# A change to a kernel

A Trainium2 kernel in Tile. Each change is traced through the code before it is run; then its result is given, and at the end why.

## The inputs

From the reference program:

~~~python
D_MODEL = 1024
BATCH = 1
SEQ = 256
DEPTH = 1
CHUNK = 64
Q_BLOCK = 128
HEAD_DIM = 64
D_MIX = D_MODEL
SB_HEADS = 8
SB_WIDTH = SB_HEADS * HEAD_DIM
RW_WIDTH = D_MIX - SB_WIDTH
RW_HEADS = RW_WIDTH // HEAD_DIM
DECAY_LORA = 64
AAA_LORA = 64
GATE_LORA = 128
RW_PROJ = 3 * RW_WIDTH + DECAY_LORA + AAA_LORA + GATE_LORA
PROJ_WIDTH = 3 * SB_WIDTH + RW_PROJ
D_FF = 2816
FFN_HALF = 0.5
RMS_EPS = 1e-6
LNX_EPS = 64e-5
GRID_W = 64
CTX_LEN = 256
EPS = 1e-6
N_HEADS = 8
HEAD_DIM_2 = D_MODEL // 16
QK_W = N_HEADS * 2 * HEAD_DIM_2
V_W = N_HEADS * 2 * HEAD_DIM_2
ATTN_SCALE = HEAD_DIM_2 ** -0.5
ROT_FREQS = HEAD_DIM_2 // 4
ROPE_BASE = 10000.0
LAMBDA_STD = 0.1
F_GROUPS = 4
F_GROUP_DIM = D_MODEL // 8
F_W = F_GROUPS * F_GROUP_DIM
Q_OFF = 0
K_OFF = Q_OFF + QK_W
V_OFF = K_OFF + QK_W
F_OFF = V_OFF + V_W
GA_OFF = F_OFF + F_W
GF_OFF = GA_OFF + D_MODEL
PROJ_W = GF_OFF + D_MODEL
N_GROUPS = 4
EXPERTS_PER_GROUP = 4
N_EXPERTS = N_GROUPS * EXPERTS_PER_GROUP
def setup_inputs(seed=0):
    out = dict(first_inputs(seed))
    for name, value in second_inputs(seed + 1).items():
        if name != "x":
            out[name + "_2"] = value
    return out
def setup_inputs(seed=0):
    import zlib
    import numpy as np
    out = dict(_drawn_inputs(seed))
    spreads = {}
    factors = {'sb_q_norm': 3.624,
     'sb_k_norm': 3.914,
     'rw_w2': 5.597,
     'rw_a0': 3.681,
     'rw_k_k': 4.615,
     'rw_k_a': 3.308,
     'rw_ln_w': 3.91,
     'rw_ln_b': 8.0,
     'norm_ffn2': 3.319,
     'b_mod_2': 3.524,
     'norm1_g_2': 8.0,
     'norm2_g_2': 6.545,
     'lam_q1_2': 64.0,
     'lam_k1_2': 64.0,
     'lam_q2_2': 5.192,
     'lam_k2_2': 4.702,
     'subln_g_2': 8.0,
     'b_router_group_2': 8.0,
     'b_router_expert_2': 8.0,
     'final_g_2': 8.106}
    for name, (base, spread) in spreads.items():
        noise = np.random.default_rng([zlib.crc32(name.encode()), seed]).standard_normal(out[name].shape)
        drawn = base * np.exp(spread * noise) if base else spread * noise
        out[name] = __import__('jax').numpy.asarray(drawn.astype(out[name].dtype))
    for name, factor in factors.items():
        out[name] = (out[name] * factor).astype(out[name].dtype)
    return out
~~~

## The kernel

This version passes the check below. Parts that the changes do not touch are left out, as marked.

~~~python
import itertools
import math
from contextlib import ExitStack
import numpy as np
import concourse.bass as bass
import concourse.tile as tile
from concourse import mybir
F32 = mybir.dt.float32
F32R = mybir.dt.float32r
I32 = mybir.dt.int32
AF = mybir.ActivationFunctionType
OP = mybir.AluOpType
AX = mybir.AxisListType
PSUM = bass.MemoryType.PSUM
T, D, FF = 256, 1024, 2816
EPS = 1e-6
KAP = math.exp(-0.5)
BIG = 1024.0
LAM_INIT = 0.8 - 0.6 * math.exp(0.0)
VEC = {}
_n = 0
for _k, _w in (("n1", 8), ("nm", 8), ("n2", 8), ("g1n", 8), ("g2n", 8), ("sbq", 1), ("sbk", 1),
# ... lines 23 to 26 left out
NV = _n
def constants():
# ... lines 29 to 64 left out
    for cc in (c1, c):
        off, parts, o = {}, [], 0
        for k, v in cc.items():
            v = np.asarray(v, np.float32)
            off[k] = (o, v.shape[1])
            o += v.shape[1]
            parts.append(v)
        out.append((np.ascontiguousarray(np.concatenate(parts, 1)), off))
    return out
(CST1, OFF1), (CST2, OFF2) = constants()
CFG = dict(
    w={"c": 21.4, "z": 6.45, "t": 3.54, "x": 0.93, "u": 0.77, "p": 1.74, "q": 5.56, "e": 7, "a": 3.58,
       "v": 0.58, "o": 2.14, "g": 16.23, "m0": 0.93, "m": 4.02, "ss": 1.8, "prep": 20, "nt": 27.85, "c2": 1.01,
       "od": 1.94, "gp": 8.5, "gb": 1.04, "vx": 0.63, "vu": 0.93, "ot": 2.37, "lo": 0.49, "lm": 1.64,
       "xv": 0.31, "tf": 3.04},
    hp=100, hot={"r": 100, "c": 50, "w": 100, "a": 50},
    nm=17, m1=4,
    order=("sssssssssssssssssssssssssssssssssrrssssPrrrrrrrsrrrrrVrrrrrrrrrrrvvvvvvvvvvvvrvrvrvrvGarvrvvrvarrvrr"
           "rrrrrabbrrrrrrrbmCWrrrrmmaammabbbamaababbabrrmmambbrrarrmmarrbrampmbbpppaambmpppppaabbcwwwwbmwwwwbmw"
           "wwwmmmmccwwwwrrmmcccwwCwWmmcrrccccrrmccrrrrrcmmcmmccrgggrmmrrrmcrrccccrrgrrccrrcmrrrrcmcgwrrcGcrrrcr"
           "ccrcrcgrmccrcccgccccwwccccccccccccwwwwwwwwwwwwwwwwwww"),
    raw=4, hi=3, fp=1, f0=(1, 0), mi=13, ri=5, hn=(9, 11),
    ffn={"4": 16, "2": 11, "1": 2, "m": 12},
    mid={"r4": 9, "r2": 6, "r1": 7, "rm": 16, "v4": 3, "s4": 6, "sm": 6, "gm": 4, "m2": 2, "mm": 2, "pm": 4, "cm": 4, "c1": 2},
    blk={"4": 9, "2": 5, "1": 7, "m": 25}, att={"4": 6, "2": 9},
    moe={"4": 4, "xe": 2, "oh": 2, "h": 3, "1": 2, "m": 16}, raws=(5, 4, 4))
class Stop(Exception):
    pass
def body(tc, I, out, dbg=None, stop=None, R=None):
    nc = tc.nc
    es = ExitStack()
    with es:
        try:
            _body(tc, nc, es, I, out, dbg or {}, stop, dict(CFG, **(R or {})))
        except Stop:
            pass
def _body(tc, nc, es, I, out, dbg, stop, R):
    pool = lambda name, bufs, **k: es.enter_context(tc.tile_pool(name=name, bufs=bufs, **k))
# ... lines 103 to 107 left out
    split = hs.enter_context(tc.tile_pool(name="split", bufs=1, reuse_waits="tile"))
    ph = ExitStack()
    es.enter_context(ph)
    PE, ACT, DVE, POOL = nc.tensor, nc.scalar, nc.vector, nc.gpsimd
    P = {"s": "", "tag": {"a": "s", "b": "s", "p": "r", "g": "r"}, "ps": 0, "n": 0, "n2": 0, "busy": False}
    gens, prio = {}, {}
    def phase(name):
        ph.close()
        P["pool"] = ph.enter_context(tc.tile_pool(name=name, bufs=1, reuse_waits="tile"))
        P["psum"] = ph.enter_context(tc.tile_pool(name="ps" + name, bufs=1, space=PSUM, reuse_waits="tile"))
        P["pairs"] = name == "mid"
        P["b"] = R[name]
        return P["pool"]
    def a4(name, dt=F32):
        return P["att"].tile([128, 1024], dt, name=name, tag="a4", bufs=R["att"]["4"])
    def a2(name, dt=F32):
        return P["att"].tile([128, 512], dt, name=name, tag="a2", bufs=R["att"]["2"])
    def alloc(kind, w, name, dt, tag=None):
        if kind == "2" and P.get("ffn2"):
            return a2(name, dt)
        t = (P["tag"].get(P["s"], P["s"]) if tag is None else tag) + kind
        if t not in P["b"]:
            t = kind
        return P["pool"].tile([128, w], dt, name=name, tag="k" + t, bufs=P["b"][t])
    def t4(name, dt=F32, tag=None):
        return alloc("4", 1024, name, dt, tag)
    def t2(name, dt=F32, tag=None):
        return alloc("2", 512, name, dt, tag)
    def t1(name, dt=F32, tag=None):
        return alloc("1", 256, name, dt, tag)
    def sm(name, w=16):
        assert w <= 32
        return alloc("m", 32, name, F32, None)[:, :w]
    def pa(name):
        t = pp.tile([128, 512], F32, name=name, tag="A", bufs=4)
        return t
    def pc(name, t):
        t = P["psum"].tile([128, 1024], F32, name=name, tag=t, bufs=1)
        return t
    def grab(keep=0):
        while len(P["free"]) <= keep:
            yield True
        return P["free"].pop()
    def pc2(name, t=None):
        if t is None:
            P["n2"] += 1
            t = "CD"[P["n2"] % 2]
        if P["pairs"]:
            t = pc(name, t)
            return [t[:, 0:512], t[:, 512:1024]]
        return [P["psum"].tile([128, 512], F32, name=name, tag=f"{t}{n}", bufs=1) for n in range(2)]
    def start(key, g, off=None):
        gens[key], prio[key] = g, None if off is None else tc.cur_priority + off
    def step(key, n=None):
        s0, p0 = P["s"], tc.cur_priority
        P["s"] = key
        if prio[key] is not None:
            tc.cur_priority = prio[key]
        run(gens[key], n)
        P["s"] = s0
        if prio[key] is not None:
            prio[key] = tc.cur_priority
            tc.cur_priority = p0
    def f32(ap):
        return ap.bitcast(F32)
    def dump(name, ap):
        if name in dbg:
            nc.gpsimd.dma_start(dbg[name], ap)
    def tables(name):
        tc.keep_in_program_order(ACT.preload_act_table_set(name + "_and_others"))
    def mark(name):
        if stop == name:
            raise Stop()
    mm = PE.matmul
    def mm3(o, l, r, first, last):
        mm(o, l[0], r[0], start=first, stop=False)
        mm(o, l[0], r[1], start=False, stop=False)
        mm(o, l[1], r[0], start=False, stop=last)
    nraw = [0]
    def raw_tile():
        return st.tile([128, 2048], F32, name="raw", tag="raw", bufs=R["raw"])
    def load_rows(src, k):
        n, i = R["raws"], nraw[0] % sum(R["raws"])
        if i < n[0]:
            raw = P["raw1"].tile([128, 2048], F32, name="rawa", tag="rawa", bufs=n[0])
        elif i < n[0] + n[1]:
            raw = raw_tile()
        else:
            raw = P["raw2"].tile([128, 2048], F32, name="rawb", tag="rawb", bufs=n[2])
        nraw[0] += 1
        nc.sync.dma_start(raw, src.rearrange("(p k) n -> p (k n)", k=k))
        return raw
    def load(src, nk, n, parts=1):
        raw = raw_tile()
        rv, sv = raw[:, :nk * n].rearrange("p (k n) -> p k n", k=nk), src.rearrange("(k p) n -> p k n", p=128)
        m = nk // parts
        for i in range(parts):
            nc.sync.dma_start(rv[:, m * i:m * i + m], sv[:, m * i:m * i + m])
        return raw
    def split_w(raw, i, sub=None, later=False):
        hi, lo = (split.tile([128, 1024], F32R, name=n, tag=n, bufs=R["hi"]) for n in ("hi", "lo"))
        r = raw[:, 1024 * i:1024 * i + 1024]
        with tc.high_priority(R["hp"] if P["ps"] else 1):
            ACT.activation(hi, r, AF.Copy)
            low = lambda: (sub or DVE).tensor_tensor(lo, r, f32(hi), op=OP.subtract)
            if not later:
                low()
        return hi, lo, low
    def picker(hl_, n):
        per = 1024 // n
        def w(k):
            s_ = slice(n * (k % per), n * (k % per) + n)
            return hl_[k // per][0][:, s_], hl_[k // per][1][:, s_]
        return w
    def chunk(src, nk, n):
        raw = load(src, nk, n)
        return picker([split_w(raw, i) for i in range(nk * n // 1024)], n)
    def cols(w, c0, n, k0=0, nk=8):
        return chunk(w[k0 * 128:(k0 + nk) * 128, c0:c0 + n], nk, n)
    def fm256(w, c0, h, l, nk=8, wk=None, ps=None):
        wk = wk() if wk else cols(w, c0, 256, 0, nk)
        ps = pa("pj") if ps is None else ps
        for f in range(2):
            for k in range(nk):
                wh, wl = wk(k)
                s_ = slice(128 * f, 128 * f + 128)
                mm3(ps[:, 256 * f:256 * f + 256], (wh[:, s_], wl[:, s_]), (h(k), l(k)), k == 0, k == nk - 1)
        return ps
# ... lines 236 to 240 left out
        ps = pa("pj")
# ... lines 242 to 250 left out
    def proj_tm_steps(w, c0, h, l, ps):
        for kh in range(2):
# ... lines 253 to 256 left out
            for k in range(4):
                K = 4 * kh + k
# ... lines 259 to 266 left out
    def wait(name):
        return -max(R["w"][name], 0.01)
    def follow(streams, order):
        late = []
        def advance(k):
            P["s"] = k
            p0, off = tc.cur_priority, R["hot"].get(k, 0)
            tc.cur_priority = p0 - off
            c = next(streams[k], None)
            tc.cur_priority += off
            return c is not True
        def retry():
            for k in dict.fromkeys(late):
                while k in late and advance(k):
                    late.remove(k)
        for k in order:
            if k.isupper():
                if k.lower() not in late:
                    advance(k.lower())
            elif k in late or not advance(k):
                late.append(k)
            elif late:
                retry()
# ... lines 290 to 298 left out
    def proj_tm(w, c0, h, l, ps, pre=None):
        for kh in range(2):
            wk = pre[kh]() if pre else cols(w, c0, 512, 4 * kh, 4)
            for k in range(4):
                K = 4 * kh + k
                wh, wl = wk(k)
                for b in range(2):
                    s = slice(128 * b, 128 * b + 128)
                    mm(ps[b], h(K)[:, s], wh, start=K == 0, stop=False)
                    mm(ps[b], h(K)[:, s], wl, start=False, stop=False)
                    mm(ps[b], l(K)[:, s], wh, start=False, stop=K == 7)
            yield
    def last3(wk, lh, ps, first, last):
        for b in range(len(ps)):
            for n in range(2):
                s_ = slice(512 * n, 512 * n + 512)
                for f in range(2):
                    wh, wl = wk(f)
                    mm3(ps[b][n], lh(f, b), (wh[:, s_], wl[:, s_]), first and f == 0, last and f == 1)
    def down256(w, j, lh, ps, first, last, by_block=False):
# ... lines 319 to 332 left out
    def yield_value(g):
        while True:
            try:
                next(g)
            except StopIteration as e:
                return e.value
    def run(g, n=None):
        k = 0
        while n is None or k < n:
            try:
                next(g)
            except StopIteration:
                return False
            k += 1
        return True
    c1 = cp.tile([128, CST1.shape[1]], F32, name="c1")
    vec = cp.tile([128, NV], F32, name="vec")
    C = lambda k: c1[:, OFF1[k][0]:OFF1[k][0] + OFF1[k][1]]
    V = lambda k, i=0, n=1: vec[:, VEC[k][0] + i:VEC[k][0] + i + n]
    x = []
    nc.sync.dma_start(vec, I["vecs"])
    for b in range(2):
        xb = cp.tile([128, D], F32, name=f"x{b}")
# ... lines 356 to 358 left out
    ones = cp.tile([128, 128], F32, name="ones")
    POOL.memset(ones, 1.0)
    ident = cp.tile([128, 128], F32, name="ident")
    POOL.affine_select(out=ident, in_=ones, pattern=[[1, 128]], compare_op=OP.is_equal, fill=0.0, base=0,
                       channel_multiplier=-1)
    H = [cp.tile([128, 1024], F32R, name=f"H{i}") for i in range(4)]
    K4 = [cp.tile([128, 1024], F32, name=f"K{i}") for i in range(4)]
    nhalf = cp.tile([128, 32], F32, name="nhalf")
    POOL.memset(nhalf, -0.5)
    nones = cp.tile([128, 128], F32, name="nones")
    POOL.memset(nones, -1.0)
    tt = DVE.tensor_tensor
    top, bot = slice(0, 64), slice(64, 128)
    halves = (top, bot)
    def rsqrt(o, ss, scale, eps, n):
        ms = sm("ms", n)
        DVE.tensor_scalar(ms, ss, scale, eps, op0=OP.mult, op1=OP.add)
        POOL.tensor_tensor(o, ms, nhalf[:, :n], op=OP.pow)
    def mean_square(o, xb, scratch):
        ss, ms = sm("ss", 2), sm("ms", 1)
        for n in range(2):
            s_ = slice(512 * n, 512 * n + 512)
            ACT.activation(scratch[:, s_], xb[:, s_], AF.Square, scale=1.0 / 32, accum_out=ss[:, n:n + 1])
        POOL.tensor_scalar(ms, ss[:, 0:1], EPS, ss[:, 1:2], op0=OP.add, op1=OP.add)
        POOL.tensor_tensor(o, ms, nhalf[:, :1], op=OP.pow)
    def normed(xs, name):
        res, rss = [], []
        for b in range(2):
            xn, rs = t4(name), sm("rs", 1)
            mean_square(rs, xs[b], xn)
            res.append(xn)
            rss.append(rs)
        for b in range(2):
            for n in range(2):
                s_ = slice(512 * n, 512 * n + 512)
                DVE.tensor_scalar(res[b][:, s_], xs[b][:, s_], rss[b], None, op0=OP.mult)
        return res
    def hl(name, tag=None):
        if tag == "H":
            h, l = H[0:2], H[2:4]
        else:
            h = [t4(name + "h", F32R, tag) for _ in range(2)]
            l = [t4(name + "l", F32R, tag) for _ in range(2)]
        v = lambda ts: (lambda k: ts[k // 4][:, 256 * (k % 4):256 * (k % 4) + 256])
        return v(h), v(l)
    def tslot(pss, k):
        return pss[(0, 2, 1, 3)[k % 4]][:, 256 * (k // 4):256 * (k // 4) + 256]
# ... lines 406 to 422 left out
    def split2(dh, dl, src):
        ACT.activation(dh, src, AF.Copy)
        tt(dl, src, f32(dh), op=OP.subtract)
# ... lines 426 to 429 left out
        part = lambda t, n: t[:, 512 * n:512 * n + 512]
        def square(b, n):
            ACT.activation(part(xn[b], n), part(xs[b], n), AF.Square, scale=1.0 / 32, accum_out=ss[b][:, n:n + 1])
        def rstd(b):
            ms = sm("ms", 1)
            POOL.tensor_scalar(ms, ss[b][:, 0:1], EPS, ss[b][:, 1:2], op0=OP.add, op1=OP.add)
            POOL.tensor_tensor(rs[b], ms, nhalf[:, :1], op=OP.pow)
        def scaled(b, n):
            DVE.tensor_scalar(part(xn[b], n), part(xs[b], n), rs[b], None, op0=OP.mult)
        def transposed(b):
            for k in range(8):
                PE.transpose(tslot(pss, k)[:, 128 * b:128 * b + 128], xn[b][:, 128 * k:128 * k + 128], ident)
        with tc.manual_schedule(engines={mybir.EngineType.Activation, mybir.EngineType.DVE, mybir.EngineType.Pool}):
# ... lines 443 to 464 left out
            def low(k):
                if bias is None:
                    DVE.scalar_tensor_tensor(l(k), tslot(pss, k), sc(k), f32(h(k)), op0=OP.mult, op1=OP.subtract)
                else:
                    tt(l(k), ts[k], f32(h(k)), op=OP.subtract)
# ... lines 470 to 486 left out
    def swiglu(xs, g, wg, wu, wd, pre=None):
# ... lines 488 to 495 left out
        acc = [pc2("acc") for _ in range(2)]
        nch = FF // 256
        pend = None
        def down(j, hT, order=False):
            s_ = lambda f, b: slice(256 * f + 128 * b, 256 * f + 128 * b + 128)
            down256(wd, j, lambda f, b: (hT[0][:, s_(f, b)], hT[1][:, s_(f, b)]), acc, j == 0, j == nch - 1, order)
# ... lines 502 to 517 left out
        def add(b, n):
            o = xs[b][:, 512 * n:512 * n + 512]
            DVE.scalar_tensor_tensor(o, acc[b][n], 0.5, o, op0=OP.mult, op1=OP.add)
        M["evac"] = add
        yield
    SC = cp.tile([128, 8, 32], F32, name="SC")
    def silu_c():
        POOL.memset(SC, 0.0)
        for r, nm in ((0, "c"), (1, "cc")):
            ACT.activation(SC[:, :, r], V(nm, 0, 8), AF.Silu)
    modF = cp.tile([128, 3, 4, 4, 2], F32, name="modF")
    sh2p, sc2p, n2p = (cp.tile([128, 8], F32, name=n) for n in ("sh2p", "sc2p", "n2p"))
# ... lines 530 to 534 left out
        tt(t, t, mrow[c], op=OP.add)
# ... lines 536 to 547 left out
    def mod_bcast(hl_, j):
        pg, q = pa("gbp"), slice(32 * j, 32 * j + 1)
        for n in range(2):
            mm(pg, onesr[q], hl_[n][q], start=n == 0, stop=n == 1, tile_position=(32 * j, 0))
        return pg
    w2i = I["w_in_2"]
    col = lambda t: (lambda k: t[:, k:k + 1])
    def modv(name, v, r, norm=None):
        t = cp.tile([128, 8], F32, name=name)
        src = modF[:, v // 2, :, 2 * (v % 2):2 * (v % 2) + 2, r].rearrange("p b j -> p j b")
        tv = t.rearrange("p (j b) -> p j b", j=2)
        if norm is None:
            DVE.tensor_copy(tv, src)
        else:
            DVE.tensor_scalar(tv, src, 1.0, None, op0=OP.add)
            tt(t, t, V(norm, 0, 8), op=OP.mult)
        mods[name] = t
    mod_src = lambda c, k: I["w_mod_2"][128 * k:128 * k + 128, 2048 * c:2048 * c + 2048]
    loaded, todo = {}, [(c, k) for c in range(3) for k in range(8)]
    def mod_load():
        c, k = todo.pop(0)
        loaded[c, k] = [(a4 if "att" in P else t4)("wm") for _ in range(2)]
        for n in range(2):
            nc.sync.dma_start(loaded[c, k][n], mod_src(c, k)[:, 1024 * n:1024 * n + 1024])
    def modulation():
        mrs = [cp.tile([128, 512], F32, name=f"modr{i}") for i in range(2)]
        for c in range(3):
            mr = mrs[c % 2]
            for kh in range(2):
                ps = pa("modp")
                for k in range(4 * kh, 4 * kh + 4):
                    wm = loaded.pop((c, k), None)
                    if wm is None:
                        todo.remove((c, k))
                        raw = st.tile([128, 2048], F32, name="raw", tag="raw", bufs=R["raw"])
# ... lines 583 to 640 left out
    def context_values(n):
        h, l = hl("", "H")
        ps = [pa("vcp") for _ in range(2)]
        yield from proj_tm_steps(w2i, 2048 + 512 * n, h, l, ps)
        for b in range(2):
            ACT.activation(K4[2 + b][:, 512 * n:512 * n + 512], ps[b], AF.Copy)
# ... lines 647 to 651 left out
    for i, _ in enumerate(swiglu(x, gain("n1"), I["ffn1_gate"], I["ffn1_up"], I["ffn1_down"], pre)):
        if i > 1 and i % 2 and len(loaded) < R["m1"]:
            mod_load()
    FIRST = (0, 256)
# ... lines 656 to 667 left out
    omu = cp.tile([128, 14], F32, name="omu")
    DVE.tensor_scalar(omu, V("mu", 0, 14), -1.0, 1.0, op0=OP.mult, op1=OP.add)
    def shift_mix(ps, xo, mu0):
        uom = [(ps[:, 256 * j:256 * j + 256], xo[:, 256 * j:256 * j + 256], mu0 + j) for j in range(2)]
        for u, o, m in uom:
            ACT.activation(o, u, AF.Copy, scale=omu[:, m:m + 1])
        for u, o, m in uom:
            DVE.scalar_tensor_tensor(o[:, 1:], u[:, 0:255], V("mu", m), o[:, 1:], op0=OP.mult, op1=OP.add)
    def done():
        M["h"] = M.get("h", 0) + 1
    def win256(c):
        return psq[c] if c in psq else (yield from fm256_steps(win, c, M["hT"], M["lT"]))
    def proj4(c0, mu0, name, xo=None):
        xo = xo or t4(name)
        for i in range(2):
            ps = yield from win256(c0 + 256 * i)
            shift_mix(ps, xo[:, 512 * i:512 * i + 512], mu0 + 2 * i)
        M[name] = xo
        done()
    def rwkv():
        hT, lT = M["hT"], M["lT"]
# ... lines 689 to 692 left out
        ps = yield from win256(3072)
# ... lines 694 to 731 left out
        DVE.tensor_tensor_scan(cs, E1, sw, 0.0, op0=OP.mult, op1=OP.add)
        tt(sw, cs, sw, op=OP.subtract)
# ... lines 734 to 739 left out
        tt(kk, kk, sq, op=OP.mult)
# ... lines 741 to 746 left out
        tt(kf, kf, xK, op=OP.mult)
        tt(av, kk, av, op=OP.mult)
# ... lines 749 to 759 left out
        LM = [[t4("LM") for _ in range(2)] for _ in range(2)]
# ... lines 761 to 781 left out
        A, TD = t1("A"), t1("TD")
# ... lines 783 to 789 left out
        Q = t2("Q")
# ... lines 791 to 798 left out
        X = t2("X")
# ... lines 800 to 806 left out
        def mm32(ps, l, r):
            for n in range(16):
                for g in range(4):
                    p_ = slice(32 * g, 32 * g + 32)
                    mm(ps[p_, 32 * n:32 * n + 32], l[p_, 32 * n:32 * n + 32], r[p_, 32 * n:32 * n + 32],
                       start=True, stop=True, tile_position=(32 * g, 32 * g))
        ps = pa("zp")
# ... lines 814 to 817 left out
        ps = pa("tp")
# ... lines 819 to 821 left out
        tt(T2, Tm, ps, op=OP.add)
        Tm = T2
        TT = t2("TT")
        DVE.transpose(TT, Tm)
        yield wait("t")
        TF = t4("TF")
        tf = TF.rearrange("p (n t) -> p n t", t=64)
        POOL.memset(TF, 0.0)
        Z = t2("Z")
# ... lines 831 to 854 left out
        XV = []
        for c in range(4):
# ... lines 857 to 863 left out
            X = t1("XV")
# ... lines 865 to 870 left out
        for c in range(4):
            X = XV[c]
# ... lines 873 to 892 left out
            if c < 3:
# ... lines 894 to 900 left out
                if c:
                    SP = t1("SP")
# ... lines 903 to 918 left out
            if c < 3:
                S = Sn
# ... lines 921 to 930 left out
    def side():
# ... lines 932 to 955 left out
        for i in range(2):
            B = t4("BKt")
# ... lines 958 to 1031 left out
        hT, lT = M["hT"], M["lT"]
# ... lines 1033 to 1072 left out
        def causal(t):
            for u in range(2):
                v = t[:, 384 * u:384 * u + 384].rearrange("p (n t) -> p n t", t=128)[:, 0:3:2, :]
                POOL.affine_select(out=v, in_=v, pattern=[[0, 2], [1, 128]], compare_op=OP.is_gt, fill=0.0, base=0,
                                   channel_multiplier=-1)
# ... lines 1078 to 1129 left out
    def rows_tm(w, h, l, ps, js=range(4)):
        for j in js:
            down256(w, j, lambda f, b: (h(2 * j + f)[:, 128 * b:128 * b + 128], l(2 * j + f)[:, 128 * b:128 * b + 128]),
                    ps, j == 0, j == 3, j == 3)
# ... lines 1134 to 1149 left out
        acc = M["acc"] = [None, None]
# ... lines 1151 to 1184 left out
    def mod_steps():
        yield wait("m0")
        for _ in range(R["nm"]):
            if next(gens["m"], True):
                break
            yield 0.95
            yield wait("m")
    with tc.manual_schedule(engines={mybir.EngineType.PE}):
# ... lines 1193 to 1196 left out
    acc = M["acc"]
# ... lines 1198 to 1206 left out
    P["att"] = att.enter_context(tc.tile_pool(name="att", bufs=1, side="right", reuse_waits="tile"))
    P["ffn2"] = True
    for i, _ in enumerate(swiglu(x, lambda k: V("n2", k), I["ffn2_gate"], I["ffn2_up"], I["ffn2_down"])):
# ... lines 1210 to 1226 left out
    DVE.tensor_reduce(l2, lpp, axis=AX.X, op=OP.add)
# ... lines 1228 to 1230 left out
    DVE.tensor_scalar(nl, nl, LAM_INIT, None, op0=OP.subtract)
    ps = pa("nlp")
    mm(ps[:, 0:1], ones[0:1, :], nl, start=True, stop=True)
    nlam = cp.tile([128, 1], F32, name="nlam")
# ... lines 1235 to 1239 left out
    def rope(ps, b, o, scale):
        cosb = C2("cos")[:, 64 * b:64 * b + 64][:, None, :].to_broadcast([128, 8, 64])
        sv = C2("sin")[:, 64 * b:64 * b + 64].rearrange("p (a r f) -> p a r f", a=2, r=2)
        pv = ps.rearrange("p (h a r f) -> p h a r f", h=8, a=2, r=2)
        t = a2("ropet")
        tv = t.rearrange("p (h a r f) -> p h a r f", h=8, a=2, r=2)
        for r in range(2):
            tt(tv[:, :, :, r, :], pv[:, :, :, 1 - r, :], sv[:, :, r, :][:, None].to_broadcast([128, 8, 2, 16]), op=OP.mult)
        tt(o.rearrange("p (h d) -> p h d", h=8), ps.rearrange("p (h d) -> p h d", h=8), cosb, op=OP.mult)
        tt(o, o, t, op=OP.add)
# ... lines 1250 to 1252 left out
        def tr(ro):
            q = a4("qk2T")
            for jj in range(2):
                pt = pa("qkt")
                for j in range(2):
                    for b in range(2):
                        PE.transpose(pt[:, 256 * j + 128 * b:256 * j + 128 * b + 128],
                                     ro[b][:, 256 * jj + 128 * j:256 * jj + 128 * j + 128], ident)
                ACT.activation(q[:, 512 * jj:512 * jj + 512], pt, AF.Copy, scale=scale)
            dst.append(q)
# ... lines 1263 to 1275 left out
    def v_proj():
        Vl.extend([a4("Vl") for _ in range(2)])
        for n in range(2):
            ps = pc2("vlp")
            yield from proj_tm(w2i, 2048 + 512 * n, hT, lT, ps)
            for b in range(2):
                ACT.activation(Vl[b][:, 512 * n:512 * n + 512], ps[b], AF.Copy)
# ... lines 1283 to 1295 left out
    def side_bank():
        side_n[0] += 1
        return P["psum"].tile([128, 512], F32, name="pj", tag=f"D{side_n[0] % 2}", bufs=1)
# ... lines 1299 to 1337 left out
        def norm(n):
            for b in range(2):
                rs = sm("rs8", 4)
                rsqrt(rs, ss8[b][:, 4 * n:4 * n + 4], 1.0 / 128, EPS, 4)
                hv = heads[b][:, 512 * n:512 * n + 512].rearrange("p (h d) -> p h d", h=4)
                tt(hv, hv, rs[:, :, None].to_broadcast([128, 4, 128]), op=OP.mult)
        def turn(n):
            ps = [side_bank() for _ in range(2)]
            for b in range(2):
                for k in range(4):
                    o = 256 * (k // 2) + 128 * b
                    PE.transpose(ps[k % 2][:, o:o + 128], heads[b][:, 512 * n + 128 * k:512 * n + 128 * k + 128], ident)
            h_, l_ = t4("aTh", F32R), t4("aTl", F32R)
            for k in range(4):
                src, o = ps[k % 2][:, 256 * (k // 2):256 * (k // 2) + 256], slice(256 * k, 256 * k + 256)
                ACT.activation(h_[:, o], src, AF.Copy, scale=sub)
                DVE.scalar_tensor_tensor(l_[:, o], src, sub, f32(h_[:, o]), op0=OP.mult, op1=OP.subtract)
            aT_.append((h_, l_))
# ... lines 1356 to 1378 left out
    def fourier():
# ... lines 1380 to 1383 left out
        AB = [t4("AB") for _ in range(2)]
        for b in range(2):
            for gg in range(2):
                ps = pa("fft")
                for g in range(2):
                    G = 2 * gg + g
# ... lines 1390 to 1393 left out
        for gg in range(2):
            ps = pa("fft2")
            for g in range(2):
                G = 2 * gg + g
# ... lines 1398 to 1416 left out
    def gate_a(i):
        ACT.activation(sga[i // 2][:, 512 * (i % 2):512 * (i % 2) + 512],
                       fm256(w2i, 3584 + 256 * i, hT, lT, ps=side_bank()), AF.Tanh, scale=0.5)
    sc2, sh2 = mods["sc2"], mods["sh2"]
    wr, rbias = cp.tile([128, 8, 20], F32, name="wr"), cp.tile([128, 20], F32, name="rbias")
    ltr = cp.tile([128, 256], F32R, name="ltr")
    def router():
        nc.sync.dma_start(wr[:, :, 0:4], I["w_router_group_2"].rearrange("(k p) n -> p k n", p=128))
        nc.sync.dma_start(wr[:, :, 4:20], I["w_router_expert_2"].rearrange("(k p) n -> p k n", p=128))
        nc.sync.dma_start(rbias, rows("rb"))
        nc.sync.dma_start(n2p.rearrange("p (h j) -> p h j", h=2),
                          bass.AP(tensor=I["n2row"].tensor, offset=I["n2row"].offset, ap=[[4, 128], [512, 2], [1, 4]]))
        DVE.tensor_copy(ltr[:, 0:128], C("lt"))
# ... lines 1430 to 1432 left out
        tt(shw, wr, b8(sh2), op=OP.mult)
        DVE.tensor_reduce(shs, shw.rearrange("p k n -> p n k"), axis=AX.X, op=OP.add)
        tt(wr, wr, b8(sc2), op=OP.mult)
        ps = pa("rbp")
# ... lines 1437 to 1451 left out
    P["raw1"] = es.enter_context(tc.tile_pool(name="raw1", bufs=1, side="right", reuse_waits="tile"))
    g1b, g2b = K4[1], K4[3]
    part = lambda t, n: t[:, 512 * n:512 * n + 512]
    for n in range(2):
        ACT.activation(part(g1b, n), mod_bcast(mhl[0], n), AF.Copy)
        ACT.activation(part(g2b, n), mod_bcast(mhl[1], 2 + n), AF.Copy)
    aTh, aTl = (lambda k, n=n: aT_[k // 4][n][:, 256 * (k % 4):256 * (k % 4) + 256] for n in range(2))
    yh, yl = hl("y2", "H")
    for i in range(4):
        pA = fm256(I["w_attn_out_2"], 256 * i, aTh, aTl)
        s_ = slice(512 * (i % 2), 512 * (i % 2) + 512)
        ya = t2("ya")
        gated(ya, sga[i // 2][:, s_], pA)
        tt(ya, ya, yF[i // 2][:, s_], op=OP.add)
        for f in range(2):
            k, yf = 2 * i + f, ya[:, 256 * f:256 * f + 256]
            ACT.activation(yh(k), yf, AF.Copy, scale=0.5)
            DVE.scalar_tensor_tensor(yl(k), yf, 0.5, f32(yh(k)), op0=OP.mult, op1=OP.subtract)
    acc = [pc2("acc") for _ in range(2)]
    rows_tm(I["w_out_2"], yh, yl, acc)
    L, rsx = cp.tile([128, 2, 20], F32, name="L"), cp.tile([128, 2], F32, name="rsx")
    xnh, xnl, xT = H[0:2], H[2:4], [t4("xT") for _ in range(2)]
    pl = pa("lgp")
    route = tc.manual_schedule(engines={mybir.EngineType.DVE, mybir.EngineType.Activation})
    route.__enter__()
    def x_add(b):
        ss, ms = sm("ss", 2), sm("ms", 1)
        for n in range(2):
            t, o = t2("mixt"), part(x[b], n)
            tt(t, acc[b][n], part(g1b, n), op=OP.mult)
            tt(o, o, t, op=OP.add)
            ACT.activation(t, o, AF.Square, scale=1.0 / 32, accum_out=ss[:, n:n + 1])
        POOL.tensor_scalar(ms, ss[:, 0:1], EPS, ss[:, 1:2], op0=OP.add, op1=OP.add)
        POOL.tensor_tensor(rsx[:, b:b + 1], ms, nhalf[:, :1], op=OP.pow)
        dump(f"x4_{b}", x[b])
    def x_turn(b):
        for kh in range(2):
            ps = pa("trp")
            for k in range(4):
                o = 512 * kh + 128 * k
                PE.transpose(ps[:, 128 * k:128 * k + 128], x[b][:, o:o + 128], ident)
            if b:
                DVE.tensor_copy(part(xT[b], kh), ps)
            else:
                ACT.activation(part(xT[b], kh), ps, AF.Copy)
    rows4 = lambda t: t.rearrange("p (h q j) -> p h j q", h=2, j=4)
    tiles4 = lambda t: t.rearrange("p (h j q) -> p h j q", h=2, j=4)
    def x_high(b):
        for h in range(2):
            ACT.activation(tiles4(xnh[b])[:, h], rows4(x[b])[:, h], AF.Copy, scale=rsx[:, b:b + 1])
    def x_low(b):
        for h in range(2):
            DVE.scalar_tensor_tensor(tiles4(xnl[b])[:, h], rows4(x[b])[:, h], rsx[:, b:b + 1], tiles4(f32(xnh[b]))[:, h],
                                     op0=OP.mult, op1=OP.subtract)
    def logits(b):
        for k in range(8):
            mm(pl[:, 32 * b:32 * b + 20], xT[b][:, 128 * k:128 * k + 128], wr[:, k, :], start=k == 0, stop=k == 7)
    rk, sel = cp.tile([128, 2, 5, 4], F32, name="rk"), cp.tile([128, 2, 4], F32, name="sel")
    m16 = cp.tile([128, 2, 16], F32R, name="m16")
# ... lines 1511 to 1517 left out
        tt(gt, vj, vi, op=OP.is_gt)
        tt(eq, vj, vi, op=OP.is_equal)
        tt(eq, eq, tri, op=OP.mult)
        tt(gt, gt, eq, op=OP.add)
# ... lines 1522 to 1538 left out
    P["raw2"] = hs.enter_context(tc.tile_pool(name="raw2", bufs=1, reuse_waits="tile"))
    mp = phase("moe")
    def s3(name, n=4):
        return sm(name, 2 * n).rearrange("p (b n) -> p b n", b=2)
# ... lines 1543 to 1545 left out
    big = lambda name, dt=F32: mp.tile([128, 2, 16], dt, name=name, tag=name, bufs=1)
# ... lines 1547 to 1549 left out
    mm(pr[:, 16:32], ltr[:, 0:128], m16[:, 1, :], start=False, stop=True)
    oh = [alloc("oh", 1024, "oh", F32R, "") for _ in range(2)]
    def one_hot(b, e0, n):
        tt(oh[b].rearrange("p (e s) -> p e s", e=16)[:, e0:e0 + n],
           C("iota")[:, None, 0:64].to_broadcast([128, n, 64]),
           pr[:, 16 * b + e0:16 * b + e0 + n, None].to_broadcast([128, n, 64]), op=OP.is_equal)
# ... lines 1556 to 1560 left out
    def fold(v, name, op, r=None):
        a, r = sm(name + "a", 4), sm(name + "f", 2) if r is None else r
        av = a.rearrange("p (b n) -> p b n", b=2)
        pt_(av, v[:, :, 0:2], v[:, :, 2:4], op=op)
        pt_(r[:, :, None], av[:, :, 0:1], av[:, :, 1:2], op=op)
        return r
    def chosen(v, name):
        a, r = big(name + "a"), s3(name)
        a = by4(a)
        pt_(a, v, g4(sel), op=OP.mult)
        pt_(a[:, :, 0:2], a[:, :, 0:2], a[:, :, 2:4], op=OP.add)
        pt_(r, a[:, :, 0], a[:, :, 1], op=OP.add)
        return r
    gl = L[:, :, 0:4]
    leg, rke = chosen(by4(L[:, :, 4:20]), "leg"), chosen(rk[:, :, 1:5], "rke")
    e1_, e2_ = s3("e1"), s3("e2")
    for i, e in enumerate((e1_, e2_)):
        POOL.tensor_scalar(e, rke, float(i), None, op0=OP.is_equal)
    ed, tg, td = sm("ed", 10), s3("tg"), s3("td")
# ... lines 1580 to 1597 left out
    ghl = mp.tile([128, 2, 2, 4], F32R, name="ghl", tag="ghl", bufs=1)
    POOL.tensor_copy(ghl[:, :, 0], gates)
    pt_(ghl[:, :, 1], gates, f32(ghl[:, :, 0]), op=OP.subtract)
    gov, ov, ovs = big("gov"), big("ov"), sm("ovs", 2)
    POOL.tensor_scalar(ov, pr16, 64.0 - BIG, None, op0=OP.is_ge)
    pt_(ov, ov, f32(m16), op=OP.mult)
    pt_(by4(gov), by4(ov), e4(gates), op=OP.mult)
    fg = K4[2]
    nc.gpsimd.dma_start(fg, bass.AP(tensor=I["final_g_2"].tensor, offset=I["final_g_2"].offset, ap=[[0, 128], [1, D]]))
    gsl = sm("gsl", 8)
    novi = mp.tile([1, 1], I32, name="novi", tag="novi", bufs=1)
    xe, hps, yaccs, hTs, backs = {}, {}, {}, {}, {}
    experts = (I["w_exp_gate_2"], I["w_exp_up_2"], I["w_exp_down_2"])
    def gather(p):
        t = alloc("xe", 2048, "xe", F32, "")
        for u in range(2):
            xe[p + u] = lambda k, u=u: t[:, 256 * k + 128 * u:256 * k + 128 * u + 128]
        for k in range(8):
            if k % 2 == 0:
                ps = pa("gat")
            o, s_ = ps[:, 256 * (k % 2):256 * (k % 2) + 256], slice(128 * k, 128 * k + 128)
            for i, w in enumerate((xnh, xnl)):
                for b in range(2):
                    mm(o, w[b][:, s_], oh[b][:, 128 * p:128 * p + 256], start=i + b == 0, stop=i + b == 2)
            DVE.tensor_scalar(t[:, 256 * k:256 * k + 256], o, sc2p[:, k:k + 1], sh2p[:, k:k + 1], op0=OP.mult, op1=OP.add)
            if p == 0 and k in (1, 3):
                one_hot(k // 2, 4, 12)
    def places():
        ps = pa("gsl")
        for p in range(8):
            o = ps[:, 4 * p:4 * p + 4].rearrange("p (h i) -> p h i", h=2)
            for b in range(2):
                mm(o, oh[b][:, 128 * p:128 * p + 128], ghl[:, b, :, 2 * (p % 2):2 * (p % 2) + 2], start=b == 0, stop=b == 1)
        v = ps[:, 0:32].rearrange("p (q h i) -> p q h i", h=2, i=2)
        for u, s_ in enumerate(halves):
            DVE.tensor_copy(gsl[s_], v[s_, :, 0, u])
            tt(gsl[s_], gsl[s_], v[s_, :, 1, u], op=OP.add)
        DVE.tensor_reduce(ovs, ov, axis=AX.X, op=OP.add)
# ... lines 1636 to 1639 left out
    def back(p):
        t = backs[p] = t1("back", F32R)
        ps = pa("oht")
        for b in range(2):
            PE.transpose(ps[:, 128 * b:128 * b + 128], f32(oh[b][:, 128 * p:128 * p + 128]), ident)
        DVE.tensor_copy(t, ps[:, 0:256])
    def pair_mm(o, l, r, first, last):
        for u in range(2):
            mm(o[halves[u]], l[:, 64 * u:64 * u + 64], r[u], start=first, stop=last, tile_position=(0, 64 * u))
    def product(p, w, ps):
        for h in range(2):
            raw = [load_rows(w[2 * p + u][512 * h:512 * h + 512], 4) for u in range(2)]
            for j in range(4):
                k = 4 * h + j
                pair_mm(ps, xe[p](k), [r[:, 512 * j:512 * j + 512] for r in raw], k == 0, k == 7)
    def gate(p):
        ps = pa("pg")
        product(p, experts[0], ps)
        hps[p] = alloc("h", 512, "hp", F32, "")
        ACT.activation(hps[p], ps, AF.Silu)
    def up(p):
        ps = pa("pu")
        product(p, experts[1], ps)
        DVE.scalar_tensor_tensor(hps[p], ps, gsl[:, p:p + 1], hps[p], op0=OP.mult, op1=OP.mult)
    def hidden_T(hp, t):
        ps = pa("eT")
        for f in range(4):
            o = 256 * (f // 2) + f % 2
            PE.transpose(ps[:, 128 * f:128 * f + 128], hp[:, o:256 * (f // 2) + 256:2], ident)
        ACT.activation(t, ps, AF.Copy)
        return t
    def down(p):
        yaccs[p] = pc2("yacc")
        raws = []
        for j in range(2):
            raws.append([load_rows(experts[2][2 * p + u][256 * j:256 * j + 256], 2) for u in range(2)])
        steps = [(f, n) for f in range(4) for n in range(2)]
        if p == 7:
            steps.sort(key=lambda v: v[1])
        for f, n in steps:
            o = 1024 * (f % 2) + 512 * n
            pair_mm(yaccs[p][n], hTs[p][:, 128 * f:128 * f + 128], [r[:, o:o + 512] for r in raws[f // 2]], f == 0, f == 3)
    def scatter(p):
        yf, yh_, yl_ = t4("yf"), t4("yh", F32R), t4("yl", F32R)
        for n in range(2):
            tt(part(yf, n), yaccs[p][n], part(g2b, n), op=OP.mult)
            ACT.activation(part(yh_, n), part(yf, n), AF.Copy)
            tt(part(yl_, n), part(yf, n), f32(part(yh_, n)), op=OP.subtract)
        def add():
            for n in range(2):
                for b in range(2):
                    r, ps = backs[p][:, 128 * b:128 * b + 128], pa("scat")
                    mm(ps, r, part(yh_, n), start=True, stop=False)
                    mm(ps, r, part(yl_, n), start=False, stop=True)
                    tt(part(x[b], n), part(x[b], n), ps, op=OP.add)
        return add
    def overflow():
        nov = nc.values_load(novi, min_val=0, max_val=512)
        with tc.If(nov > 0):
            xo = []
            for b in range(2):
                t, xT = t4("yf"), t4("yh")
                tt(t, f32(xnh[b]), f32(xnl[b]), op=OP.add)
                for k in range(8):
                    ps = pa("gat")
                    PE.transpose(ps[:, 0:128], t[:, 128 * k:128 * k + 128], ident)
                    DVE.tensor_scalar(xT[:, 128 * k:128 * k + 128], ps[:, 0:128], sc2p[:, k:k + 1], sh2p[:, k:k + 1],
                                      op0=OP.mult, op1=OP.add)
                xo.append(xT)
            acc = [pc2("yacc") for _ in range(2)]
            for e in range(16):
                hp, hT = t4("hp"), t4("hT")
                hp, hT = ([part(t, b) for b in range(2)] for t in (hp, hT))
                for w in range(2):
                    ps = [pa("pg") for _ in range(2)]
                    for h in range(2):
                        raw = load_rows(experts[w][e][512 * h:512 * h + 512], 4)
                        for j in range(4):
                            k = 4 * h + j
                            for b in range(2):
                                mm(ps[b], xo[b][:, 128 * k:128 * k + 128], raw[:, 512 * j:512 * j + 512], start=k == 0,
                                   stop=k == 7)
                    for b in range(2):
                        if w:
                            DVE.scalar_tensor_tensor(hp[b], ps[b], gov[:, b, e:e + 1], hp[b], op0=OP.mult, op1=OP.mult)
                        else:
                            ACT.activation(hp[b], ps[b], AF.Silu)
                for b in range(2):
                    hidden_T(hp[b], hT[b])
                for j in range(2):
                    raw = load_rows(experts[2][e][256 * j:256 * j + 256], 2)
                    for i in range(2):
                        f = 2 * j + i
                        for b in range(2):
                            for n in range(2):
                                o = 1024 * i + 512 * n
                                mm(acc[b][n], hT[b][:, 128 * f:128 * f + 128], raw[:, o:o + 512], start=e == 0 and f == 0,
                                   stop=e == 15 and f == 3)
            for b in range(2):
                t = t4("yf")
                for n in range(2):
                    tt(part(t, n), acc[b][n], part(g2b, n), op=OP.mult)
                    tt(part(x[b], n), part(x[b], n), part(t, n), op=OP.add)
    gather(0)
    route.__exit__(None, None, None)
    with tc.manual_schedule(engines={mybir.EngineType.PE}):
        add = None
        for p in range(8):
            gate(p)
            if p:
                down(p - 1)
                add = scatter(p - 1)
            else:
                places()
            up(p)
            if p % 2 and p < 7:
                gather(p + 1)
            back(p)
            if add:
                add()
            hTs[p] = hidden_T(hps[p], alloc("h", 512, "hT", F32, ""))
            if p == 6:
                overflow()
        down(7)
        scatter(7)()
    xn, sq = [t4("xn") for _ in range(2)], t4("sq")
    rs, ss = [sm("rs", 1) for _ in range(2)], [sm("ss", 2) for _ in range(2)]
    for n in range(2):
        for b in range(2):
            ACT.activation(part(sq, n), part(x[b], n), AF.Square, scale=1.0 / 32, accum_out=ss[b][:, n:n + 1])
            if not (b and n):
                tt(part(xn[b], n), part(x[b], n), part(fg, n), op=OP.mult)
    for b in range(2):
        ms = sm("ms", 1)
        POOL.tensor_scalar(ms, ss[b][:, 0:1], EPS, ss[b][:, 1:2], op0=OP.add, op1=OP.add)
        POOL.tensor_tensor(rs[b], ms, nhalf[:, :1], op=OP.pow)
    for b in range(2):
        for n in range(2):
            o = part(xn[b], n)
            if b and n:
                DVE.scalar_tensor_tensor(o, part(x[b], n), rs[b], part(fg, n), op0=OP.mult, op1=OP.mult)
            elif n:
                DVE.tensor_scalar(o, o, rs[b], None, op0=OP.mult)
            else:
                ACT.activation(o, o, AF.Copy, scale=rs[b])
            (nc.sync if n else nc.scalar).dma_start(out[0, 128 * b:128 * b + 128, 512 * n:512 * n + 512], o)
def arrays_of(inputs):
    a = {k: np.ascontiguousarray(np.asarray(v)) for k, v in inputs.items()}
# ... lines 1788 to 1809 left out
def kernel(**inputs):
# ... lines 1811 to 1815 left out
    for name, a in arrays_of(inputs).items():
        arrays[f"in_{name}_dram"] = a
        args[name] = nc.dram_tensor(f"in_{name}_dram", a.shape, mybir.dt.from_np(a.dtype), kind="ExternalInput").ap()
    out = nc.dram_tensor("out_0_dram", (1, T, D), F32, kind="ExternalOutput").ap()
    with _tile.TileContext(nc) as tc:
        body(tc, args, out)
    r = _run(nc, [arrays], core_ids=[0])
    return r.results[0]["out_0_dram"]
~~~

## The check

Each version is built for the chip and then run in the instruction-level simulator with its race detector on. The run must end, and the outputs must be finite and agree with the reference within bounds. A version can fail by a data race, a semaphore race, a deadlock, NaN or inf, wrong values, a read of memory that it has not written, or a refusal by the build. The simulator fills memory that was never written with NaN and refuses most reads of bytes that still belong to an earlier tile. Tile gives a tile its slot at its first write; tiles of one tag take their slots in the order in which the code first writes them, while other ready work may be reordered; a deadlock over slots is found when the kernel is built.

## Change 1, to the kernel above

~~~diff
--- before.py
+++ after.py
@@ -87,7 +87,7 @@
     ffn={"4": 16, "2": 11, "1": 2, "m": 12},
     mid={"r4": 9, "r2": 6, "r1": 7, "rm": 16, "v4": 3, "s4": 6, "sm": 6, "gm": 4, "m2": 2, "mm": 2, "pm": 4, "cm": 4, "c1": 2},
     blk={"4": 9, "2": 5, "1": 7, "m": 25}, att={"4": 6, "2": 9},
-    moe={"4": 4, "xe": 2, "oh": 2, "h": 3, "1": 2, "m": 16}, raws=(5, 4, 4))
+    moe={"f": 1, "2": 4, "4": 4, "xe": 2, "oh": 2, "h": 3, "1": 2, "m": 16}, raws=(5, 4, 2))
 class Stop(Exception):
     pass
 def body(tc, I, out, dbg=None, stop=None, R=None):
@@ -1646,20 +1646,24 @@
     def pair_mm(o, l, r, first, last):
         for u in range(2):
             mm(o[halves[u]], l[:, 64 * u:64 * u + 64], r[u], start=first, stop=last, tile_position=(0, 64 * u))
-    def product(p, w, ps):
-        for h in range(2):
-            raw = [load_rows(w[2 * p + u][512 * h:512 * h + 512], 4) for u in range(2)]
+    ahead = {}
+    def fetch(p, i):
+        n = 512 if i < 2 else 256
+        return [[load_rows(experts[i][2 * p + u][n * h:n * h + n], n // 128) for u in range(2)] for h in range(2)]
+    def product(p, i, ps):
+        raws = ahead.pop((p, i), None) or fetch(p, i)
+        for h, raw in enumerate(raws):
             for j in range(4):
                 k = 4 * h + j
                 pair_mm(ps, xe[p](k), [r[:, 512 * j:512 * j + 512] for r in raw], k == 0, k == 7)
     def gate(p):
         ps = pa("pg")
-        product(p, experts[0], ps)
+        product(p, 0, ps)
         hps[p] = alloc("h", 512, "hp", F32, "")
         ACT.activation(hps[p], ps, AF.Silu)
     def up(p):
         ps = pa("pu")
-        product(p, experts[1], ps)
+        product(p, 1, ps)
         DVE.scalar_tensor_tensor(hps[p], ps, gsl[:, p:p + 1], hps[p], op0=OP.mult, op1=OP.mult)
     def hidden_T(hp, t):
         ps = pa("eT")
@@ -1670,9 +1674,7 @@
         return t
     def down(p):
         yaccs[p] = pc2("yacc")
-        raws = []
-        for j in range(2):
-            raws.append([load_rows(experts[2][2 * p + u][256 * j:256 * j + 256], 2) for u in range(2)])
+        raws = ahead.pop((p, 2), None) or fetch(p, 2)
         steps = [(f, n) for f in range(4) for n in range(2)]
         if p == 7:
             steps.sort(key=lambda v: v[1])
@@ -1694,52 +1696,44 @@
                     tt(part(x[b], n), part(x[b], n), ps, op=OP.add)
         return add
     def overflow():
+        def some(w, k, i, n):
+            t = alloc("f", 1024, "few", F32, "")
+            nc.sync.dma_start(t.rearrange("p (k n) -> p k n", k=n), w.rearrange("(p k) n -> p k n", k=k)[:, i:i + n])
+            return t
         nov = nc.values_load(novi, min_val=0, max_val=512)
         with tc.If(nov > 0):
-            xo = []
-            for b in range(2):
-                t, xT = t4("yf"), t4("yh")
-                tt(t, f32(xnh[b]), f32(xnl[b]), op=OP.add)
-                for k in range(8):
-                    ps = pa("gat")
-                    PE.transpose(ps[:, 0:128], t[:, 128 * k:128 * k + 128], ident)
-                    DVE.tensor_scalar(xT[:, 128 * k:128 * k + 128], ps[:, 0:128], sc2p[:, k:k + 1], sh2p[:, k:k + 1],
-                                      op0=OP.mult, op1=OP.add)
-                xo.append(xT)
-            acc = [pc2("yacc") for _ in range(2)]
-            for e in range(16):
-                hp, hT = t4("hp"), t4("hT")
-                hp, hT = ([part(t, b) for b in range(2)] for t in (hp, hT))
-                for w in range(2):
-                    ps = [pa("pg") for _ in range(2)]
-                    for h in range(2):
-                        raw = load_rows(experts[w][e][512 * h:512 * h + 512], 4)
-                        for j in range(4):
-                            k = 4 * h + j
-                            for b in range(2):
-                                mm(ps[b], xo[b][:, 128 * k:128 * k + 128], raw[:, 512 * j:512 * j + 512], start=k == 0,
-                                   stop=k == 7)
-                    for b in range(2):
-                        if w:
-                            DVE.scalar_tensor_tensor(hp[b], ps[b], gov[:, b, e:e + 1], hp[b], op0=OP.mult, op1=OP.mult)
-                        else:
-                            ACT.activation(hp[b], ps[b], AF.Silu)
+            e_ = mybir.EngineType
+            with tc.manual_schedule(engines={e_.PE, e_.DVE, e_.Activation, e_.Pool, e_.SP}):
                 for b in range(2):
-                    hidden_T(hp[b], hT[b])
-                for j in range(2):
-                    raw = load_rows(experts[2][e][256 * j:256 * j + 256], 2)
-                    for i in range(2):
-                        f = 2 * j + i
-                        for b in range(2):
+                    t, xT = t4("yf"), t4("yh")
+                    tt(t, f32(xnh[b]), f32(xnl[b]), op=OP.add)
+                    for k in range(8):
+                        ps = pa("gat")
+                        PE.transpose(ps[:, 0:128], t[:, 128 * k:128 * k + 128], ident)
+                        DVE.tensor_scalar(xT[:, 128 * k:128 * k + 128], ps[:, 0:128], sc2p[:, k:k + 1], sh2p[:, k:k + 1],
+                                          op0=OP.mult, op1=OP.add)
+                    acc = pc2("yacc")
+                    for e in range(16):
+                        hp=t2("hp")
+                        for i in range(2):
+                            ps = pa("pg")
+                            for k in range(8):
+                                if k % 2 == 0:
+                                    raw = some(experts[i][e][512 * (k // 4):512 * (k // 4) + 512], 4, k % 4, 2)
+                                mm(ps, xT[:, 128 * k:128 * k + 128], part(raw, k % 2), start=k == 0, stop=k == 7)
+                            if i:
+                                DVE.scalar_tensor_tensor(hp, ps, gov[:, b, e:e + 1], hp, op0=OP.mult, op1=OP.mult)
+                            else:
+                                ACT.activation(hp, ps, AF.Silu)
+                        hT = hidden_T(hp, t2("hT"))
+                        for f in range(4):
+                            raw = some(experts[2][e][256 * (f // 2):256 * (f // 2) + 256], 2, f % 2, 1)
                             for n in range(2):
-                                o = 1024 * i + 512 * n
-                                mm(acc[b][n], hT[b][:, 128 * f:128 * f + 128], raw[:, o:o + 512], start=e == 0 and f == 0,
-                                   stop=e == 15 and f == 3)
-            for b in range(2):
-                t = t4("yf")
-                for n in range(2):
-                    tt(part(t, n), acc[b][n], part(g2b, n), op=OP.mult)
-                    tt(part(x[b], n), part(x[b], n), part(t, n), op=OP.add)
+                                mm(acc[n], hT[:, 128 * f:128 * f + 128], part(raw, n), start=e + f == 0, stop=e == 15 and f == 3)
+                    t = t4("yf")
+                    for n in range(2):
+                        tt(part(t, n), acc[n], part(g2b, n), op=OP.mult)
+                        tt(part(x[b], n), part(x[b], n), part(t, n), op=OP.add)
     gather(0)
     route.__exit__(None, None, None)
     with tc.manual_schedule(engines={mybir.EngineType.PE}):
@@ -1759,6 +1753,7 @@
                 add()
             hTs[p] = hidden_T(hps[p], alloc("h", 512, "hT", F32, ""))
             if p == 6:
+                ahead.update({k: fetch(*k) for k in ((7, 0), (6, 2), (7, 1))})
                 overflow()
         down(7)
         scatter(7)()
~~~

### Trace

1. The hunks, in order.
- CFG: `moe` gains tag "f" (1 slot, 4 KiB per partition) and tag "2" (4 slots, 2 KiB each). `raws` goes from (5, 4, 4) to (5, 4, 2), so `rawb` has 2 slots and the rotation has period 11 instead of 13.
- `ahead`, `fetch`, `product`: a product loads all four raw tiles ([128, 2048] fp32) before its matmuls, or takes them from `ahead`.
- `gate`, `up`: pass index 0 or 1 instead of the tensor.
- `down`: loads through `fetch(p, 2)` or `ahead`.
- `overflow`: new loader `some` on tag "kf", `hp` and `hT` through `t2`, one block b at a time, an inner `manual_schedule` over five engines, no raw tiles inside the If.
- Main loop: at p == 6, twelve loads, for (7,0), (6,2), (7,1), are written ahead of `overflow()`.

2. Does `fetch` load the same rows? For i < 2, n = 512, k = 4, rows 512h..512h+512, as before. For i = 2, n = 256, k = 2, as in the old `down`. The nesting is [h][u], used as `enumerate(raws)` and `raws[f // 2]`. The keys (7,0), (6,2), (7,1) match `gate(7)`, `down(6)`, `up(7)`. The operands are unchanged.

3. Slot count of the raw ring. `load_rows` picks `i = nraw[0] % sum(R["raws"])`: i 0..4 go to `rawa` (5 slots), 5..8 to `raw` (`R["raw"]` = 4 slots), 9..10 to `rawb` (2 slots). That makes 11 slots. Within each tag load N takes the slot freed by the oldest tile, which is load N − 11. Any 12 consecutive loads hold one residue twice, so one tag receives its slot count plus one.

4. Loads by hand, counting from the first expert load. Whether `load_rows` is called earlier in left-out lines is not shown; by step 3 an offset changes only which tag overflows.
- p = 0: gate 0..3, up 4..7.
- p = 1: gate 8..11, down(0) 12..15, up 16..19. Load 11 needs load 0 released, whose readers are the gate(0) matmuls, already traced.
- p = 3: starts at 8 + 2·12 = 32; each fetch holds 4 tiles against 11 slots.
- p = 6: 68..79, total 80.
- Prefetch: loads 80..83 (gate 7), 84..87 (down 6), 88..91 (up 7). Residues mod 11: 3,4,5,6,7,8,9,10,0,1,2,3.
`rawa` receives loads 80, 81, 88, 89, 90, 91: six tiles for five slots. Load 91 can have a slot only after one of 80, 81, 88, 89, 90 is released. The earliest is 80, read by `pair_mm` of `gate(7)` at h = 0.

5. Is that wait satisfiable? The code order is: loads 80..91, then `with tc.If(nov > 0):`, then `gate(7)`. All readers of the five held `rawa` tiles, in `gate(7)` and `up(7)`, are traced after the If. An If is scheduled as a discrete unit, with no interleaving of inside and outside instructions. The chain, if load 91 stays ahead of the If on `nc.sync`:
- load 91 waits for the release of load 80;
- that release waits for the gate(7) matmuls on PE;
- those stand after the If in PE order, fixed by `tc.manual_schedule(engines={mybir.EngineType.PE})`, and the If has PE work;
- the If's matmuls read `few` tiles loaded by `nc.sync.dma_start` in `some`, on the same queue behind load 91.
That is a closed cycle. It opens only if load 91 is emitted after the If. It was traced before the If, and the outer manual schedule pins only PE, so SP work is reorderable among ready work. Whether the builder may carry an instruction traced before an If across it is not settled by the printed lines. What the lines show is that 12 tiles are first written before the If and none is read before it, with 11 slots.

6. A count against the passing code. With (5, 4, 4) there were 13 slots, and inside the If each raw tile was read before the next ones were needed; no raw tile was live across the If. With 13 slots the 12 prefetched tiles would fit. The reduction by two slots (16 KiB) pays for "f" and "2" (4 + 8 = 12 KiB), and leaves the ring one slot short of the prefetch. Space falls by 4 KiB net, so no overflow of SBUF follows from these tags.

7. Tags of the new names. `alloc("f", 1024, "few", F32, "")` gives t = "f", present in `moe`, tag "kf". `t2("hp")` goes through `if kind == "2" and P.get("ffn2"): return a2(name, dt)`. `P["ffn2"] = True` is printed; a reset is not, and lines 1210 to 1226 and 1437 to 1451 are left out. The passing code calls `t2("ya")` and `t2("mixt")` after `raw1` takes the right side, and "blk" has a "2" entry. The finding does not rest on this.

8. `some` indexing. For gate and up, `"(p k) n -> p k n"` with k = 4 over 512 rows gives [128, 4, 512]; slice i:i+2 with i = k % 4 in {0, 2}; the destination is [128, 2, 512]. At k = 0 it loads j = 0,1; k = 1 reads `part(raw, 1)`; k = 6 loads half 1, j = 2,3; k = 7 reads j = 3. This equals the old `raw[:, 512 * j:...]`. For down, [128, 2, 1024] sliced at f % 2 gives [128, 1, 1024], and `part(raw, n)` equals the old offset 1024·i + 512·n. The single slot alternates load, two matmuls, release, with every reader traced before the next load.

9. PSUM and small tags in the If. `acc = pc2("yacc")` is taken once per b, with `start=e + f == 0` opening each bank and `stop` at e = 15, f = 3. Two `pc2` calls keep the C/D parity of the old code. `yaccs[5]` is consumed by `scatter(5)` before the If, and `down(6)` comes after it. Tag "k4" per b holds t, xT, then a second t; the first t is released after its transposes, and b = 1 needs at most 3 live of 4. `hp` is written by Silu before the i = 1 read; `hT` is wholly written by `ACT.activation(t, ps, AF.Copy)`. DVE instructions take at most one PSUM tensor input each. Dependencies on `x[b]` are tracked per tile as before.

10. The inner `manual_schedule` nests inside the PE one and inside the If. Program order there has each writer ahead of its readers, so by data it adds no cycle of its own; whether nesting is accepted is builder behaviour not printed.

11. Weighing. Indexing and accumulation flags hold (steps 2, 8, 9), so wrong values are unlikely. The slot shortage of steps 4 and 5 is independent of the data and of whether the If is taken: twelve raw tiles written before the If, read only after it, against eleven slots. The forecast is a deadlock over slots found at build. A pass would need load 91 to be moved behind the If; a refusal of the nested schedule or of the `t2` pool is a lesser possibility.

Verdict before the run: it deadlocks (chance of passing: 22 in 100).

### Result

The version passed the check.

## Why change 1 passed

A near version deadlocked:

~~~text
DeadlockException: Deadlock detected!
Tile hp_10030 (needed by I-10000, BassTileConditionalBlock from kernel.py::1704) is waiting for a slot of tag 'kh' of pool 'moe' (bufs=3); only 1 of that tag's slots is held (by hT_9955), but this control-flow block can't start until as many are free as its body uses.
Tile rawa_12085 (needed by I-12086, InstDMACopy from kernel.py::198) is waiting for a slot of tag 'rawa' (without tag= or offset=, a tile's tag is its name) of pool 'raw1' (bufs=5); all of that tag's slots are held by rawa_12083, rawa_9962, rawa_9964, rawa_9966, rawa_9984.
[cut]
~~~

From that version to this one:

~~~diff
--- before.py
+++ after.py
@@ -88,5 +88,5 @@
     mid={"r4": 9, "r2": 6, "r1": 7, "rm": 16, "v4": 3, "s4": 6, "sm": 6, "gm": 4, "m2": 2, "mm": 2, "pm": 4, "cm": 4, "c1": 2},
     blk={"4": 9, "2": 5, "1": 7, "m": 25}, att={"4": 6, "2": 9},
-    moe={"4": 3, "f": 1, "xe": 2, "oh": 2, "h": 3, "1": 2, "m": 16}, raws=(5, 4, 4))
+    moe={"f": 1, "2": 4, "4": 4, "xe": 2, "oh": 2, "h": 3, "1": 2, "m": 16}, raws=(5, 4, 2))
 class Stop(Exception):
     pass
@@ -1703,34 +1703,36 @@
         nov = nc.values_load(novi, min_val=0, max_val=512)
         with tc.If(nov > 0):
-            for b in range(2):
-                t, xT = t4("yf"), t4("yh")
-                tt(t, f32(xnh[b]), f32(xnl[b]), op=OP.add)
-                for k in range(8):
-                    ps = pa("gat")
-                    PE.transpose(ps[:, 0:128], t[:, 128 * k:128 * k + 128], ident)
-                    DVE.tensor_scalar(xT[:, 128 * k:128 * k + 128], ps[:, 0:128], sc2p[:, k:k + 1], sh2p[:, k:k + 1],
-                                      op0=OP.mult, op1=OP.add)
-                acc = pc2("yacc")
-                for e in range(16):
-                    hp = alloc("h", 512, "hp", F32, "")
-                    for i in range(2):
-                        ps = pa("pg")
-                        for k in range(8):
-                            if k % 2 == 0:
-                                raw = some(experts[i][e][512 * (k // 4):512 * (k // 4) + 512], 4, k % 4, 2)
-                            mm(ps, xT[:, 128 * k:128 * k + 128], part(raw, k % 2), start=k == 0, stop=k == 7)
-                        if i:
-                            DVE.scalar_tensor_tensor(hp, ps, gov[:, b, e:e + 1], hp, op0=OP.mult, op1=OP.mult)
-                        else:
-                            ACT.activation(hp, ps, AF.Silu)
-                    hT = hidden_T(hp, alloc("h", 512, "hT", F32, ""))
-                    for f in range(4):
-                        raw = some(experts[2][e][256 * (f // 2):256 * (f // 2) + 256], 2, f % 2, 1)
-                        for n in range(2):
-                            mm(acc[n], hT[:, 128 * f:128 * f + 128], part(raw, n), start=e + f == 0, stop=e == 15 and f == 3)
-                t = t4("yf")
-                for n in range(2):
-                    tt(part(t, n), acc[n], part(g2b, n), op=OP.mult)
-                    tt(part(x[b], n), part(x[b], n), part(t, n), op=OP.add)
+            e_ = mybir.EngineType
+            with tc.manual_schedule(engines={e_.PE, e_.DVE, e_.Activation, e_.Pool, e_.SP}):
+                for b in range(2):
+                    t, xT = t4("yf"), t4("yh")
+                    tt(t, f32(xnh[b]), f32(xnl[b]), op=OP.add)
+                    for k in range(8):
+                        ps = pa("gat")
+                        PE.transpose(ps[:, 0:128], t[:, 128 * k:128 * k + 128], ident)
+                        DVE.tensor_scalar(xT[:, 128 * k:128 * k + 128], ps[:, 0:128], sc2p[:, k:k + 1], sh2p[:, k:k + 1],
+                                          op0=OP.mult, op1=OP.add)
+                    acc = pc2("yacc")
+                    for e in range(16):
+                        hp=t2("hp")
+                        for i in range(2):
+                            ps = pa("pg")
+                            for k in range(8):
+                                if k % 2 == 0:
+                                    raw = some(experts[i][e][512 * (k // 4):512 * (k // 4) + 512], 4, k % 4, 2)
+                                mm(ps, xT[:, 128 * k:128 * k + 128], part(raw, k % 2), start=k == 0, stop=k == 7)
+                            if i:
+                                DVE.scalar_tensor_tensor(hp, ps, gov[:, b, e:e + 1], hp, op0=OP.mult, op1=OP.mult)
+                            else:
+                                ACT.activation(hp, ps, AF.Silu)
+                        hT = hidden_T(hp, t2("hT"))
+                        for f in range(4):
+                            raw = some(experts[2][e][256 * (f // 2):256 * (f // 2) + 256], 2, f % 2, 1)
+                            for n in range(2):
+                                mm(acc[n], hT[:, 128 * f:128 * f + 128], part(raw, n), start=e + f == 0, stop=e == 15 and f == 3)
+                    t = t4("yf")
+                    for n in range(2):
+                        tt(part(t, n), acc[n], part(g2b, n), op=OP.mult)
+                        tt(part(x[b], n), part(x[b], n), part(t, n), op=OP.add)
     gather(0)
     route.__exit__(None, None, None)
~~~

The rule comes from the near version's message: a control-flow block "can't start until as many are free as its body uses". A tag used inside `tc.If(nov > 0)` must therefore not be short of slots because of a tile that is read only after the If.

The near version took `hp = alloc("h", 512, "hp", F32, "")` and its `hT` from tag 'kh' (bufs=3). One slot belongs to `hTs[6]`, the message's hT_9955, written just before `overflow()` and read by `down(6)` after it. The block waits for that slot and the release waits for the block. `hp=t2("hp")` and `t2("hT")`, with `"2": 4`, take the body off 'kh'. The original kernel was protected the same way, by `t4("hp"), t4("hT")`.

The `rawa` line is a consequence. With period 13, loads 80, 81, 82 and 91 go to `rawa`, matching rawa_9962, 9964, 9966 and 9984. rawa_12083 is then likely load 92 of `down(7)`, traced after the If yet holding a slot while the block has not started. So the If does not fix the position of outside loads. With period 11, load 91 likely just waits: the body uses no raw tag and reads nothing it writes.

The separate effects of `"4": 4`, `raws=(5, 4, 2)` and the inner `manual_schedule` are not run. Whether the If was taken is not printed.

On a chip. No chip run of this version is shown, and a pass in the simulator leaves that open.

The trace in hindsight. Step 5 went wrong: "What the lines show is that 12 tiles are first written before the If". The twelve loads are traced there, not necessarily written there. The count of step 4 is right (six `rawa` tiles, five slots), but a tile gets its slot at its first write, and other ready work may be reordered. The outer schedule pins only `mybir.EngineType.PE`, the new body loads through `some` on tag "kf", and nothing in it depends on load 91. The step named this exit, then step 11 repeated "twelve raw tiles written before the If" and forecast the deadlock on it; the passing version has that shortage and builds.

Step 9 gave a true count but not the deciding test with "at most 3 live of 4". The message's test is free slots at the block's start. Steps 5, 6 and 9 looked at the raw and `yacc` tiles around the If, but no step looked at which tiles of the other tags are held across it; `hTs[6]` on "kh" would have shown why `t2("hp")` matters.

To carry over. When a change prefetches before a `tc.If` or retags tiles inside it, list the tiles held across the block and check whether the body allocates from the same tags. A surplus load on a tag the body does not use, issued from an engine that no outer `manual_schedule` pins, need not block it.
